# A change to a kernel

A Trainium2 kernel in Tile. Each change is traced through the code before it is run; then its result is given, and at the end why.

## The inputs

From the reference program:

~~~python
D_MODEL = 2048
BATCH = 1
SEQ = 512
DEPTH = 1
CHUNK = 64
LEFT_CHUNKS = 8
BAND = LEFT_CHUNKS + 1
N_HEADS = 16
HEAD_DIM = 64
ATTN_WIDTH = N_HEADS * HEAD_DIM
MAX_REL = 128
POOL_WINDOWS = (2, 4, 8, 16)
N_POOL_GROUPS = len(POOL_WINDOWS)
POOL_WIDTH = D_MODEL // 2
POOL_GROUP = POOL_WIDTH // N_POOL_GROUPS
IN_WIDTH = 3 * ATTN_WIDTH + POOL_WIDTH + 2 * D_MODEL
D_FF = ((8 * D_MODEL + 3 * 256 - 1) // (3 * 256)) * 256
EPS = 1e-6
NEG_INF = -1e30
kernel_name = "hybrid_chunk_attn_pool_gated_block"
_drawn_inputs = setup_inputs
def setup_inputs(seed: int = 0) -> dict:
    key = jax.random.key(seed)
    ks = jax.random.split(key, 16)
    f32 = jnp.float32
    def nrm(k, shape, fan_in):
        return jax.random.normal(k, shape, f32) * (fan_in ** -0.5)
    def gain(k, shape):
        return 1.0 + 0.02 * jax.random.normal(k, shape, f32)
    return {
        "x": jax.random.normal(ks[0], (BATCH, SEQ, D_MODEL), f32),
        "norm_mix": gain(ks[1], (DEPTH, D_MODEL)),
        "w_in": nrm(ks[2], (DEPTH, D_MODEL, IN_WIDTH), D_MODEL),
        "rel_bias": 0.1 * jax.random.normal(ks[3], (DEPTH, N_HEADS, 2 * MAX_REL + 1), f32),
        "pool_w": nrm(ks[4], (DEPTH, N_POOL_GROUPS, POOL_GROUP, POOL_GROUP), POOL_GROUP),
        "pool_scale": gain(ks[5], (DEPTH, POOL_WIDTH)),
        "w_branch_a": nrm(ks[6], (DEPTH, ATTN_WIDTH, D_MODEL), ATTN_WIDTH),
        "w_branch_b": nrm(ks[7], (DEPTH, POOL_WIDTH, D_MODEL), POOL_WIDTH),
        "w_out": nrm(ks[8], (DEPTH, D_MODEL, D_MODEL), D_MODEL),
        "norm_ffn": gain(ks[9], (DEPTH, D_MODEL)),
        "w_gate_up": nrm(ks[10], (DEPTH, D_MODEL, 2 * D_FF), D_MODEL),
        "w_down": nrm(ks[11], (DEPTH, D_FF, D_MODEL), D_FF),
        "norm_final": gain(ks[12], (D_MODEL,)),
    }
def setup_inputs(seed=0):
    import zlib
    import numpy as np
    out = dict(_drawn_inputs(seed))
    spreads = {}
    factors = {'norm_mix': 5.199,
     'rel_bias': 8.0,
     'pool_scale': 5.705,
     'norm_ffn': 14.193,
     'norm_final': 8.448}
    for name, (base, spread) in spreads.items():
        noise = np.random.default_rng([zlib.crc32(name.encode()), seed]).standard_normal(out[name].shape)
        drawn = base * np.exp(spread * noise) if base else spread * noise
        out[name] = __import__('jax').numpy.asarray(drawn.astype(out[name].dtype))
    for name, factor in factors.items():
        out[name] = (out[name] * factor).astype(out[name].dtype)
    return out
~~~

## The kernel

This version passes the check below. Parts that the changes do not touch are left out, as marked.

~~~python
import math
from collections import deque
from contextlib import ExitStack
import concourse.bass as bass
import concourse.tile as tile
from concourse import mybir
from concourse._compat import with_exitstack
from concourse.masks import make_identity
F32 = mybir.dt.float32
F32R = mybir.dt.float32r
AF = mybir.ActivationFunctionType
ALU = mybir.AluOpType
AX = mybir.AxisListType
P = 128
EPS = 1e-6
NEG_INF = -1e30
MAX_REL = 128
WINDOWS = (2, 4, 8, 16)
N_SLOTS = 31
N_SLOTS_B = 16
KU = 4
CU = 256
AHEAD = 3
SPLIT = 3
FIRST_CUTS = (2, 2, 4, 4, 4)
WARM = 7
PRODUCTS = ("P1", "P5", "P6", "P3", "P7", "P2", "P4")
NP = len(PRODUCTS)
NPAIR = 4
N_RAW2 = 6
N_C = 6
LOAD_AHEAD = 7
PAD_CONST, PAD_CONST1, PAD_SLOTS, PAD_RIGHT = 88, 64, 80, 120
T_BY_DMA = False
@with_exitstack
def hybrid_block_kernel(
    ctx: ExitStack,
    tc: tile.TileContext,
    x: bass.AP,
    norm_mix: bass.AP,
    w_in: bass.AP,
    rel_bias: bass.AP,
# ... lines 43 to 52 left out
):
    nc = tc.nc
    _, S, D = x.shape
    NT = S // P
    KD = D // P
    H = rel_bias.shape[1]
    AW = w_branch_a.shape[1]
    DH = AW // H
    KA = AW // P
    PWID = w_branch_b.shape[1]
    KB = PWID // P
    F = w_down.shape[1]
    KF = F // P
    assert S == 512 and DH == 64
    x = x[0]
    w_in, w_out, w_gate_up, w_down = w_in[0], w_out[0], w_gate_up[0], w_down[0]
    w_branch_a, w_branch_b, pool_w = w_branch_a[0], w_branch_b[0], pool_w[0]
    out = out[0]
    const = ctx.enter_context(tc.tile_pool(name="const", bufs=1))
    const.tile([P, PAD_CONST], F32, name="pad")
    stage = ctx.enter_context(tc.tile_pool(name="stage", bufs=1))
    early = ctx.enter_context(ExitStack())
    const1 = early.enter_context(tc.tile_pool(name="const1", bufs=1))
    const1.tile([P, PAD_CONST1], F32, name="pad1")
    slots = early.enter_context(tc.tile_pool(name="slots", bufs=N_SLOTS))
    xtiles = ctx.enter_context(ExitStack())
    padr = ctx.enter_context(tc.tile_pool(name="padr", bufs=1, side="right"))
    padr.tile([P, PAD_RIGHT], F32, name="pad2")
    xhl = xtiles.enter_context(tc.tile_pool(name="xhl", bufs=2 * KD, side="right"))
    early_ps = ctx.enter_context(ExitStack())
    psum = early_ps.enter_context(tc.tile_pool(name="psum", bufs=1, space=bass.MemoryType.PSUM))
    ctx.enter_context(tc.manual_schedule())
    serial = [0]
    def slot(dt=F32, name="t", pool=None):
        serial[0] += 1
        if pool is not None:
            return pool.tile([P, 512], dt, tag="b", name=f"{name}_{serial[0]}")
        return slots.tile([P, 512], dt, tag="t", name=f"{name}_{serial[0]}")
    def bank(kind):
        serial[0] += 1
        return psum.tile([P, 512], F32, tag=kind, name=f"ps{kind}_{serial[0]}", bufs=3 if kind == "d" else 5)
    mm = nc.tensor.matmul
    units = []
    def rows(w, r0, nk, c0, ncol):
        return w[r0:r0 + nk * P, c0:c0 + ncol].rearrange("(k p) c -> p k c", p=P)
    def add_panel(w, nk, c0, r0=0, cuts=None):
        k = 0
        for n in cuts or [KU] * (nk // KU):
            units.append((rows(w, r0 + k * P, n, c0, CU), n))
            k += n
        assert k == nk
    state = {"load": 0, "hi": 0, "lo": 0, "use": 0}
    raw_t, hi_t, lo_t, behind = {}, {}, {}, []
    def staged(kind, i, dt=F32R):
        return stage.tile([P, KU * CU], dt, tag=kind, name=f"{kind}{i}", bufs=AHEAD if kind == "raw" else SPLIT)
    def ku(t, nk):
        return t[:, :nk * CU].rearrange("p (k c) -> p k c", c=CU)
    def load_to(n):
        while state["load"] < min(n, len(units)):
            i = state["load"]
            ap, nk = units[i]
            raw_t[i] = staged("raw", i, F32)
            nc.sync.dma_start(ku(raw_t[i], nk), ap)
            state["load"] += 1
    def hi_to(n):
        while state["hi"] < min(n, len(units)):
            i = state["hi"]
            m = units[i][1] * CU
            load_to(i + 1)
            hi_t[i] = staged("hi", i)
            nc.scalar.activation(hi_t[i][:, :m], raw_t[i][:, :m], AF.Copy)
            state["hi"] += 1
    def lo_to(n):
        while state["lo"] < min(n, len(units)):
            i = state["lo"]
            m = units[i][1] * CU
            hi_to(i + 1)
            lo_t[i] = staged("lo", i)
            nc.vector.tensor_tensor(lo_t[i][:, :m], raw_t[i][:, :m], hi_t[i].bitcast(F32)[:, :m], op=ALU.subtract)
            del raw_t[i]
            state["lo"] += 1
    def next_unit():
        i = state["use"]
        state["use"] += 1
        ready = i + (SPLIT if i >= len(FIRST_CUTS) else 2)
        hi_to(ready)
        if i < len(FIRST_CUTS):
            lo_to(ready)
        else:
            behind.append(ready)
        load_to(ready + AHEAD - 1)
        nk = units[i][1]
        return ku(hi_t.pop(i), nk), ku(lo_t.pop(i), nk), nk
    active, waiting, later = [], deque(), []
    since = [99]
    spacing = [6]
    def step():
        now, later[:] = list(later), []
        for fn in now:
            fn()
        since[0] += 1
        if waiting and since[0] >= spacing[0]:
            active.append(waiting.popleft())
            since[0] = 0
        for g in list(active):
            if next(g, "end") == "end":
                active.remove(g)
        for n in behind:
            lo_to(n)
            load_to(n + AHEAD)
        behind.clear()
    def drain():
        while active or waiting or later:
            step()
    def product(ps, wh, wl, ah, al, start, stop):
        mm(ps, wl, ah, start=start, stop=False)
        mm(ps, wh, ah, start=False, stop=False)
        mm(ps, wh, al, start=False, stop=stop)
    def panel(nk, ah, al, evac, before=None, kind="d"):
        banks = [bank(kind), bank(kind)]
        k0, half = 0, 0
        while k0 < nk:
# ... lines 175 to 186 left out
            k0 += n
    def split(src, name, scale=None, pool=None):
        h = slot(F32R, name + "h", pool)
        l = slot(F32R, name + "l", pool)
        if scale is None:
            nc.scalar.activation(h, src, AF.Copy)
            later.append(lambda: nc.vector.tensor_tensor(l, src, h.bitcast(F32), op=ALU.subtract))
        else:
            nc.scalar.activation(h, src, AF.Copy, scale=scale)
            later.append(lambda: nc.vector.scalar_tensor_tensor(
                l, src, scale, h.bitcast(F32), op0=ALU.mult, op1=ALU.subtract))
        return h, l
    def newton(y, a, t):
        nc.vector.tensor_tensor(t, y, y, op=ALU.mult)
        nc.vector.tensor_tensor(t, t, a, op=ALU.mult)
        nc.vector.tensor_scalar(y, y, -0.5, None, op0=ALU.mult)
        nc.vector.scalar_tensor_tensor(y, t, -3.0, y, op0=ALU.add, op1=ALU.mult)
    NB = AW // CU
# ... lines 205 to 210 left out
    GA, GB = 3 * AW + PWID, 3 * AW + PWID + D
    x_cols = [(0, 128), (128, 128), (256, 256), (512, 512), (1024, 512), (1536, 512)]
    xpool = ctx.enter_context(ExitStack())
    xn_pool = xpool.enter_context(tc.tile_pool(name="xn", bufs=1, reuse_waits="tile"))
    xn = [xn_pool.tile([P, NT, n], F32, name=f"xn{c}") for c, (f0, n) in enumerate(x_cols)]
    grow = const1.tile([KD, P], F32, name="grow")
    grow2 = const1.tile([KD + KB, P], F32, name="grow2")
# ... lines 218 to 222 left out
    ident = const.tile([P, P], F32, name="ident")
    make_identity(nc, ident)
    warm = slot(mybir.dt.bfloat16, "warm")
    slots.tile([P, PAD_SLOTS], F32, tag="pad3", name="pad3", bufs=1)
# ... lines 227 to 230 left out
    BW = 640
# ... lines 232 to 236 left out
    for _ in range(WARM):
        mm(w_ps, warm[:, :P], warm, start=True, stop=True)
    gains = const.tile([P, 2 * KD + KB], F32, name="gains")
# ... lines 240 to 242 left out
    xt_dram = [tc.dram_tile([P, 512], F32, name=f"xt{k}_dram") for k in range(KD)]
    XH, XL = [None] * KD, [None] * KD
    def turn_x(k):
# ... lines 246 to 250 left out
        XH[k], XL[k] = (xhl.tile([P, 512], F32R, tag="x", name=f"x{n}{k}") for n in "hl")
# ... lines 252 to 255 left out
        nc.vector.tensor_tensor(XL[k], xt, XH[k].bitcast(F32), op=ALU.subtract)
        nc.gpsimd.dma_start(xt_dram[k], xt)
    ssq = const.tile([P, NT, len(x_cols)], F32, name="ssq")
    junk = const1.tile([P, 512], F32, name="junk")
    rstd = const.tile([P, NT], F32, name="rstd")
    r_bc = const1.tile([P, 512], F32, name="r_bc")
    small = const.tile([P, 2, NT], F32, name="small")
    def squares(c):
        for t in range(NT):
            nc.vector.tensor_tensor_reduce(out=junk[:, :x_cols[c][1]], in0=xn[c][:, t], in1=xn[c][:, t], scale=1.0,
                                           scalar=0.0, op0=ALU.mult, op1=ALU.add, accum_out=ssq[:, t, c:c + 1])
            if t % 2:
                yield
    def row_rstd(ss, y, a, tmp):
        nc.vector.tensor_reduce(a, ss, axis=AX.X, op=ALU.add)
        nc.vector.tensor_scalar(a, a, 1.0 / D, EPS, op0=ALU.mult, op1=ALU.add)
        nc.scalar.activation(y, a, AF.Sqrt)
        nc.vector.reciprocal(y, y)
        newton(y, a, tmp)
    def first_norm(then):
        yield
        yield
        for c in range(len(x_cols)):
            yield from squares(c)
        row_rstd(ssq, rstd, small[:, 0], small[:, 1])
        yield
# ... lines 282 to 285 left out
        ps = bank("a")
        nc.tensor.transpose(ps[:, :KD + KB], grow2, ident[:KD + KB, :KD + KB])
        nc.vector.tensor_copy(gains[:, KD:], ps[:, :KD + KB])
        yield
        yield from then()
    rb_dram = tc.dram_tile([H, BW], F32, name="rb_dram")
    last = 2 * MAX_REL
    nc.gpsimd.tensor_copy(rb_sb[:, last + 1:], rb_sb[:, last:last + 1].to_broadcast([H, 512 - last - 1]))
    nc.gpsimd.dma_start(rb_dram[:, :512], rb_sb)
    nc.gpsimd.dma_start(rb_dram[:, 512:], rb_sb[:, 512 - (BW - 512):])
    Q, K, KL, VS, YA = {}, {}, {}, {}, {}
    y_dram = {(b, j): tc.dram_tile([P, 512], F32, name=f"y{b}{j}_dram") for b in "ab" for j in range(KB)}
    LOHALF, HIHALF = slice(0, DH), slice(DH, 2 * DH)
    def evac_q(pair, ps):
        tmp = slot(F32, "qf")
        nc.vector.scalar_tensor_tensor(tmp, ps, 1.0 / math.sqrt(DH), r_bc, op0=ALU.mult, op1=ALU.mult)
        qa, qb = slot(F32R, "qa"), slot(F32R, "qb")
        nc.scalar.activation(qa[LOHALF], tmp[LOHALF], AF.Copy)
        nc.scalar.activation(qb[HIHALF], tmp[HIHALF], AF.Copy)
        def rest():
            nc.vector.tensor_tensor(qa[HIHALF], tmp[LOHALF], qa.bitcast(F32)[LOHALF], op=ALU.subtract)
            nc.vector.tensor_tensor(qb[LOHALF], tmp[HIHALF], qb.bitcast(F32)[HIHALF], op=ALU.subtract)
        later.append(rest)
        Q[2 * pair], Q[2 * pair + 1] = qa, qb
    def evac_k(pair, ps):
        tmp = slot(F32, "kf")
        nc.vector.tensor_tensor(tmp, ps, r_bc, op=ALU.mult)
        ka, kb, kl = slot(F32R, "ka"), slot(F32R, "kb"), slot(F32R, "kl")
        nc.scalar.activation(ka[LOHALF], tmp[LOHALF], AF.Copy)
        nc.scalar.activation(kb[HIHALF], tmp[HIHALF], AF.Copy)
        nc.scalar.activation(ka[HIHALF], tmp[LOHALF], AF.Copy)
        nc.scalar.activation(kb[LOHALF], tmp[HIHALF], AF.Copy)
        def rest():
            nc.vector.tensor_tensor(kl[LOHALF], tmp[LOHALF], ka.bitcast(F32)[LOHALF], op=ALU.subtract)
            nc.vector.tensor_tensor(kl[HIHALF], tmp[HIHALF], kb.bitcast(F32)[HIHALF], op=ALU.subtract)
        later.append(rest)
        K[2 * pair], K[2 * pair + 1] = ka, kb
        KL[pair] = kl
    def panel_v(i, pool):
        banks = [bank("d"), bank("d")]
        k0 = 0
        while k0 < KD:
            hi, lo, n = next_unit()
            for b in range(2):
                for k in range(n):
                    kk = k0 + k
                    for t in (2 * b, 2 * b + 1):
                        o = banks[b][:, (t % 2) * CU:(t % 2 + 1) * CU]
                        tok = slice(t * P, (t + 1) * P)
                        first = kk == 0 and t % 2 == 0
                        final = kk == KD - 1
                        mm(o, XH[kk][:, tok], hi[:, k], start=first, stop=False, skip_group_check=True)
                        mm(o, XH[kk][:, tok], lo[:, k], start=False, stop=False, skip_group_check=True)
                        mm(o, XL[kk][:, tok], hi[:, k], start=False, stop=final, skip_group_check=True)
                step()
                if k0 + n == KD:
                    for t in (2 * b, 2 * b + 1):
                        evac_v(i, t, banks[b][:, (t % 2) * CU:(t % 2 + 1) * CU], pool)
            k0 += n
    def evac_v(i, t, ps, pool):
        vs = slot(F32R, "vs", pool)
        v4 = vs.rearrange("p (h s d) -> p h s d", s=2, d=DH)
        p3 = ps.rearrange("p (h d) -> p h d", d=DH)
        r = rstd[:, t:t + 1]
        nc.scalar.activation(v4[:, :, 0], p3, AF.Copy, scale=r)
        later.append(lambda: nc.vector.scalar_tensor_tensor(
            v4[:, :, 1], p3, r, v4.bitcast(F32)[:, :, 0], op0=ALU.mult, op1=ALU.subtract))
        VS[i, t] = vs
    S_AT = {3: (0, 0), 2: (1, 0), 0: (1, 384), 1: (2, 0)}
    T_AT = {0: (0, 0), 1: (1, 0), 3: (1, 384), 2: (2, 0)}
    T_LEN = (512, 512, 256)
    def attention(h):
        i, pair, odd = h // (CU // DH), h // 2, h % 2
        hh = h % (CU // DH)
        hi_half = HIHALF if odd else LOHALF
        q, k, kl = Q.pop(h), K.pop(h), KL[pair]
        bias = slot(F32, "bias")
        nc.sync.dma_start(bias, bass.AP(tensor=rb_dram.tensor, offset=rb_dram.offset + h * BW + 1,
                                        ap=[[1, P], [1, 512]]))
        nc.gpsimd.memset(bias[0:64, 0:64], NEG_INF)
        stat = slots.tile([P, 4, NT], F32, tag="stat", name=f"stat{h}", bufs=3)
        mx, neg, den, inv = (stat[:, n] for n in range(4))
        ps = {}
        def scores(t):
            b, c = S_AT[t]
            if c == 0:
                ps[b] = bank("a")
            n = (t + 1) * P
            o = ps[b][:, c:c + n]
            tok = slice(t * P, (t + 1) * P)
            mm(o, q[:, tok], k[:, :n], start=True, stop=False)
            mm(o, q[hi_half, tok], kl[hi_half, :n], start=False, stop=True)
        sc = {}
        def biased(t):
            b, c = S_AT[t]
            if c == 0:
                sc[b] = slot(F32, "sc")
            n = (t + 1) * P
            nc.vector.tensor_tensor_reduce(out=sc[b][:, c:c + n], in0=ps[b][:, c:c + n],
                                           in1=bias[:, 0:n][:, ::-1], scale=1.0, scalar=-3.0e38,
                                           op0=ALU.add, op1=ALU.max, accum_out=mx[:, t:t + 1])
# ... lines 387 to 411 left out
        def turn(kt):
            b, c = T_AT[kt]
            if c == 0:
                tp[b] = bank("a")
            for t in range(kt, NT):
                sb, sc0 = S_AT[t]
                o = c + (t - kt) * P
                nc.tensor.transpose(tp[b][:, o:o + P], sc[sb][:, sc0 + kt * P:sc0 + (kt + 1) * P], ident)
        def parts_h(b):
            n = T_LEN[b]
            ph[b] = slot(F32R, "ph")
            nc.scalar.activation(ph[b][:, :n], tp[b][:, :n], AF.Copy)
        def parts_l(b):
            n = T_LEN[b]
            pl[b] = slot(F32R, "pl")
            nc.vector.tensor_tensor(pl[b][:, :n], tp[b][:, :n], ph[b].bitcast(F32)[:, :n], op=ALU.subtract)
        turn(0)
        yield
# ... lines 430 to 461 left out
    X_TURNS = {0: (2,), 1: (3,), 2: (4, 5), 3: (6, 7), 4: (8, 9), 5: (10, 11), 6: (12, 13), 7: (14, 15)}
    def turn_ahead(half):
        for k in X_TURNS.get(half, ()):
            turn_x(k)
    q0 = []
    def q0_evac():
        for m in range(2):
            evac_q(m, q0[m])
            yield
# ... lines 471 to 477 left out
    for i in range(NB):
        if i == 0:
# ... lines 480 to 484 left out
            mid = midpool.enter_context(tc.tile_pool(name="mid", bufs=N_SLOTS_B, reuse_waits="tile"))
        else:
            panel(KD, XH, XL, lambda oc, ps, i=i: evac_q(2 * i + oc, ps))
            panel(KD, XH, XL, lambda oc, ps, i=i: evac_k(2 * i + oc, ps))
        panel_v(i, mid)
        for h in range(CU // DH):
            waiting.append(attention(i * (CU // DH) + h))
    U = {}
    def evac_u(m, ps):
        U[m] = slot(F32, "u", mid)
        nc.vector.tensor_tensor(U[m], ps, r_bc, op=ALU.mult)
    inv_cnt = const1.tile([P, len(WINDOWS), 16], F32, name="inv_cnt")
# ... lines 497 to 499 left out
    def pooling(g):
        w = WINDOWS[g]
        pw = slot(F32, "pw")
        nc.sync.dma_start(pw.rearrange("p (k e) -> p k e", k=2), pool_w[g].rearrange("(k p) e -> p k e", p=P))
        pwh, pwl = split(pw, "pw")
        yield
        dh, dl = [], []
        for j in range(2):
            u = U.pop(2 * g + j)
            prev, sh = u, 1
            while sh < w:
                s = slot(F32, "s")
                nc.vector.tensor_tensor(s[:, sh:], prev[:, sh:], prev[:, :512 - sh], op=ALU.add)
                nc.vector.tensor_copy(s[:, :sh], prev[:, :sh])
                prev, sh = s, sh * 2
                yield
            d = slot(F32, "d")
            nc.vector.scalar_tensor_tensor(d[:, w:], prev[:, w:], 1.0 / w, u[:, w:], op0=ALU.mult, op1=ALU.subtract)
            nc.vector.tensor_tensor(d[:, :w], prev[:, :w], inv_cnt[:, g, :w], op=ALU.mult)
            nc.vector.tensor_tensor(d[:, :w], d[:, :w], u[:, :w], op=ALU.subtract)
            a, b = split(d, "d")
            dh.append(a)
# ... lines 522 to 524 left out
        for e in range(2):
# ... lines 526 to 530 left out
            yield
            yb = slot(F32, "yb")
            nc.scalar.activation(yb, ps, AF.Copy, scale=gains[:, 2 * KD + m:2 * KD + m + 1])
            nc.gpsimd.dma_start(y_dram["b", m], yb)
            yield
    late = ctx.enter_context(ExitStack())
    pools = {}
    righted = ctx.enter_context(ExitStack())
    def forms_pool(which, side):
        pools[which] = (righted if side == "right" else late).enter_context(
            tc.tile_pool(name=f"forms{which}", bufs=1, side=side, reuse_waits="tile"))
    def new_forms(which):
        serial[0] += 1
        return {p: pools[which].tile([P, NPAIR, 2, 256], F32R, tag=f"f{p}", name=f"f{p}_{serial[0]}") for p in PRODUCTS}
    live = [0]
    def new_half():
        while live[0] >= 2:
            yield
        live[0] += 1
        serial[0] += 1
        return pools["half"].tile([P, 2, 2, 512], F32, tag="h", name=f"half_{serial[0]}", bufs=2)
    building = [False]
    def build(forms, h, half):
        while building[0]:
            yield
        building[0] = True
        yield from build_forms(forms, h, half)
        live[0] -= 1
        building[0] = False
    def build_forms(forms, h, half):
        prs = slice(2 * h, 2 * h + 2)
        a11, a12 = half[:, :, 0, 0:256], half[:, :, 1, 0:256]
        a21, a22 = half[:, :, 0, 256:512], half[:, :, 1, 256:512]
        serial[0] += 1
        s = pools["half"].tile([P, 2, 256], F32, tag="s", name=f"s_{serial[0]}", bufs=1)
        s3 = pools["half"].tile([P, 2, 256], F32, tag="s3", name=f"s3_{serial[0]}", bufs=1)
        tt = nc.vector.tensor_tensor
        plan = [("P1", a11, 1), ("P5", s, 1), ("P7", s3, 1), ("P6", s, -1), ("P2", a12, 1), ("P3", s, 1), ("P4", a22, 1)]
        def low(p, src, sign):
            hi, lo = forms[p][:, prs, 0].bitcast(F32), forms[p][:, prs, 1]
            if sign > 0:
                tt(lo, src, hi, op=ALU.subtract)
            else:
                nc.vector.scalar_tensor_tensor(lo, src, -1.0, hi, op0=ALU.mult, op1=ALU.subtract)
        tt(s, a22, a21, op=ALU.subtract)
        tt(s3, a11, a21, op=ALU.subtract)
        for n, (p, src, sign) in enumerate(plan):
            nc.scalar.activation(forms[p][:, prs, 0], src, AF.Copy, scale=float(sign))
            if n:
                low(*plan[n - 1])
            if n == 2:
                tt(s, s, a11, op=ALU.add)
            elif n == 4:
                tt(s, s, a12, op=ALU.subtract)
            yield
        low(*plan[-1])
    def build_from(forms, tiles):
        hs = []
        for h in range(2):
            half = yield from new_half()
            for j in range(4):
                nc.sync.dma_start(half[:, j // 2, j % 2], tiles[4 * h + j])
            hs.append(half)
            yield
        for h in range(2):
            yield from build(forms, h, hs[h])
    def ctile():
        serial[0] += 1
        return cpools[-1].tile([P, 2, 512], F32, tag="c", name=f"c_{serial[0]}")
    def bank2(kind):
        serial[0] += 1
        if kind == "a":
            return ps2.tile([P, 512], F32, tag="a", name=f"psa_{serial[0]}", bufs=2)
        return ps2.tile([P, 2, 512], F32, tag=kind, name=f"ps{kind}_{serial[0]}", bufs=2 if kind == "x" else 1)
    jobs, wunits = [], []
    class Job:
        def __init__(self, w, k0, npair, c1, c2, forms, done, acc=None, preload=None):
            self.w, self.k0, self.npair, self.c, self.forms = w, k0, npair, (c1, c2), forms
            self.done, self.acc, self.preload = done, acc, preload
            self.base = len(wunits)
            self.nh = npair // 2
            jobs.append(self)
            for p in PRODUCTS:
                for h in range(self.nh):
                    wunits.append((self, p, h))
            self.raw = {}
        def quarter(self, s, f, h):
            r0 = (self.k0 + 4 * h) * P
            v = self.w[r0:r0 + 4 * P, self.c[f]:self.c[f] + 512]
            return v.rearrange("(k s p) c -> s p k c", s=2, p=P)[s]
        def at(self, p, h):
            return self.base + PRODUCTS.index(p) * self.nh + h
    loads = []
    def plan_loads():
        for j in jobs:
            for h in range(j.nh):
                loads.append((j.at("P1", h), j, "11", h))
                loads.append((j.at("P5", h) - (4 if T_BY_DMA else 0), j, "t1" if T_BY_DMA else "12", h))
                loads.append((j.at("P6", h), j, "22", h))
                if T_BY_DMA:
                    loads.append((j.at("P7", h) - 4, j, "t3", h))
                loads.append((j.at("P2", h), j, "21", h))
        loads.sort(key=lambda x: x[0])
    def rawtile(j, q, h):
        serial[0] += 1
        name = f"r{q}_{serial[0]}"
        if q == ("t1" if T_BY_DMA else "11"):
            t = stage.tile([P, KU * CU], F32, tag="raw", name=name, bufs=AHEAD)
        else:
            t = rawp.tile([P, KU * CU], F32, tag="r", name=name)
        j.raw[q, h] = t
        return t
    def wide(t):
        return t.rearrange("p (k c) -> p k c", c=512)
    def load2_to(n):
        while loads and loads[0][0] <= n:
            _, j, q, h = loads.pop(0)
            t = rawtile(j, q, h)
            s, f = {"11": (0, 0), "12": (0, 1), "21": (1, 0), "22": (1, 1), "t1": (0, 0), "t3": (1, 1)}[q]
            nc.sync.dma_start(wide(t), j.quarter(s, f, h))
            if q[0] == "t":
                nc.gpsimd.dma_start(wide(t), j.quarter(0, 1, h), accum_op=ALU.add)
    st2 = {"t": 0, "hi": 0, "lo": 0}
    def source(i):
        j, p, h = wunits[i]
        a = ("t1" if T_BY_DMA else "11") if p in ("P5", "P6") else "11"
        q = {"P1": "11", "P5": a, "P6": a, "P3": "22", "P7": "t3" if T_BY_DMA else "12", "P2": "21", "P4": "21"}[p]
        return j.raw[q, h]
# ... lines 659 to 674 left out
    def hi2_to(n):
        while st2["hi"] < min(n, len(wunits)):
            i = st2["hi"]
            t_to(i + 1)
            hi_t[-1 - i] = staged("hi", f"w{i}")
            nc.scalar.activation(hi_t[-1 - i], source(i), AF.Copy)
            st2["hi"] += 1
    def lo2_to(n):
        while st2["lo"] < min(n, len(wunits)):
            i = st2["lo"]
            hi2_to(i + 1)
            lo_t[-1 - i] = staged("lo", f"w{i}")
            nc.vector.tensor_tensor(lo_t[-1 - i], source(i), hi_t[-1 - i].bitcast(F32), op=ALU.subtract)
            st2["lo"] += 1
    TOK = (slice(0, P), slice(P, 2 * P))
# ... lines 690 to 715 left out
    def run_job(j):
        forms, o = j.forms, {}
        X, Y = bank2("x"), None
        for n, p in enumerate(PRODUCTS):
            if p in ("P5", "P2"):
                Y = bank2("y")
            ps = Y if p in ("P5", "P3", "P2") else X
            for h in range(j.nh):
                i = j.base + n * j.nh + h
                load2_to(i + LOAD_AHEAD)
                t_to(i + SPLIT + 1)
                hi2_to(i + SPLIT)
                lo2_to(i + SPLIT)
                hi, lo = wide(hi_t.pop(-1 - i)), wide(lo_t.pop(-1 - i))
                for t in range(2):
                    for k in range(2):
                        fh, fl = forms[p][:, 2 * h + k, 0, TOK[t]], forms[p][:, 2 * h + k, 1, TOK[t]]
                        first = p in ("P1", "P5", "P2") and h == 0 and k == 0
                        last = h == j.nh - 1 and k == 1
                        mm(ps[:, t], fh, lo[:, k], start=first, stop=False, skip_group_check=True)
                        mm(ps[:, t], fh, hi[:, k], start=False, stop=False, skip_group_check=True)
                        mm(ps[:, t], fl, hi[:, k], start=False, stop=last, skip_group_check=True)
                step()
                if h == j.nh - 1:
                    later.append(lambda p=p, ps=ps: evacuate(j, p, ps, o))
                    if j is jobs[-1] and p in ("P2", "P4"):
                        step()
    def tok2(ap, th, c0):
        return ap[th * 256:(th + 1) * 256, c0:c0 + 512].rearrange("(t p) c -> p t c", p=P)
    BLK = ("11", "12", "21", "22")
    x1p = {(p, b): tc.dram_tile([P, 2, 512], F32, name=f"x1p{p}{b}") for p in range(2) for b in BLK}
    x1d = {(p, b): tc.dram_tile([P, 2, 512], F32, name=f"x1d{p}{b}") for p in range(2) for b in BLK}
    ssq1 = const.tile([P, NT, 4], F32, name="ssq1")
    sq = const.tile([P, 512], F32, name="sq")
    r2 = const.tile([P, NT], F32, name="r2")
    fin = const.tile([P, 2, NT], F32, name="fin")
    def turned(src, th, half):
        for c2 in range(2):
            ps = bank2("a")
            for c in range(2):
                for t in range(2):
                    nc.tensor.transpose(ps[:, (2 * c + t) * P:(2 * c + t + 1) * P],
                                        src[:, t, (2 * c2 + c) * P:(2 * c2 + c + 1) * P], ident)
            yield
            o = half[:, c2, :, th * 256:(th + 1) * 256]
            nc.scalar.activation(o, ps.rearrange("p (s n) -> p s n", s=2), AF.Copy)
    def x1_squares(p, b, c):
        th, fb = int(b[0]) - 1, int(b[1]) - 1
        nc.gpsimd.dma_start(x1d[p, b], c)
        yield
        for t in range(2):
            nc.scalar.activation(sq, c[:, t], AF.Square,
                                 accum_out=ssq1[:, 2 * th + t, 2 * p + fb:2 * p + fb + 1])
            yield
    def turned_all(forms, fb, cs, m0=None):
        half = yield from new_half()
        for n in range(4):
            ps = bank2("a")
            for tt in range(NT):
                nc.tensor.transpose(ps[:, tt * P:(tt + 1) * P], cs[tt // 2][:, tt % 2, n * P:(n + 1) * P], ident)
            yield
            g = 1.0 if m0 is None else gains[:, m0 + n:m0 + n + 1]
            nc.scalar.activation(half[:, n // 2, n % 2], ps, AF.Copy, scale=g)
        yield from build(forms() , fb, half)
    def gu_of(p):
        if p not in gu_forms:
            gu_forms[p] = new_forms("AB"[p])
        return gu_forms[p]
    def wait_then(n, g):
        for _ in range(n):
            yield
        yield from g
    def in_turn(*gs):
        for g in gs:
            yield from g
    def o_done(kb, p):
        ready = {}
        def done(b, c):
            if kb == 0:
                nc.gpsimd.dma_start(x1p[p, b], c)
                return
            ready[b] = c
            active.append(wait_then(3 if b == "12" else 1, x1_squares(p, b, c)))
            if b[0] == "2":
                fb = int(b[1]) - 1
                cs = ready["1" + b[1]], c
                active.append(wait_then(2, turned_all(lambda: gu_of(p), fb, cs, KD + p * 8 + fb * 4)))
        return done
    gu_forms = {}
    zp = {(p, b): tc.dram_tile([P, 2, 512], F32, name=f"zp{p}_{b}") for p in range(4) for b in BLK}
    sg = {(f, p, th): tc.dram_tile([P, 2, 512], F32, name=f"sg{f}_{p}_{th}")
          for f in range(2) for p in range(4) for th in range(2)}
    td = {(p, b): tc.dram_tile([P, 2, 512], F32, name=f"t{p}_{b}") for p in range(2) for b in BLK}
    m_forms = {}
    branch_run = [0]
    def z_done(kb, p):
        def gate(b, c):
            th, f = int(b[0]) - 1, int(b[1]) - 1
            for t in range(2):
                nc.scalar.activation(c[:, t], c[:, t], AF.Sigmoid, scale=rstd[:, 2 * th + t:2 * th + t + 1])
                yield
            nc.gpsimd.dma_start(sg[f, p, th], c)
        def done(b, c):
            if kb == 0:
                nc.gpsimd.dma_start(zp[p, b], c)
            else:
                active.append(wait_then(2 if b == "12" else 0, gate(b, c)))
        return done
    def gated(which, p, b, c):
        s = ctile()
        nc.sync.dma_start(s, sg[which, 2 * p + int(b[1]) - 1, int(b[0]) - 1])
        yield
        yield
        nc.vector.tensor_tensor(c, c, s, op=ALU.mult)
    def b_done(p):
        def store_t(b, c):
            yield from gated(0, p, b, c)
            nc.gpsimd.dma_start(td[p, b], c)
        def done(b, c):
            active.append(store_t(b, c))
        return done
    def a_done(p):
        ready = {}
        def merge(b, c):
            yield from gated(1, p, b, c)
            nc.gpsimd.dma_start(c, td[p, b], accum_op=ALU.add)
            ready[b] = c
            if b[0] == "2":
                fb = int(b[1]) - 1
                yield
                yield
                yield from turned_all(lambda: m_forms[p] if p in m_forms else m_forms.setdefault(p, new_forms("AB"[p])),
                                      fb, (ready["1" + b[1]], c))
        def done(b, c):
            active.append(merge(b, c))
        return done
    def second_norm():
        row_rstd(ssq1, r2, fin[:, 0], fin[:, 1])
        yield
    NG = F // 512
    gp = {(p, b): tc.dram_tile([P, 2, 512], F32, name=f"gp{p}_{b}") for p in range(NG) for b in BLK}
    hid = {}
    def hidden(p, th, gate, up):
        for t in range(2):
            nc.scalar.activation(gate[:, t], gate[:, t], AF.Silu, scale=r2[:, 2 * th + t:2 * th + t + 1])
        yield
        for t in range(2):
            nc.vector.scalar_tensor_tensor(up[:, t], up[:, t], r2[:, 2 * th + t:2 * th + t + 1], gate[:, t],
                                           op0=ALU.mult, op1=ALU.mult)
            yield
        yield
        if p not in hid:
            hid[p] = yield from new_half()
        yield from turned(up, th, hid[p])
        if th == 1:
            yield from build_down(p)
    def g_done(kb, p):
        got = {}
        def done(b, c):
            if kb == 0:
                nc.gpsimd.dma_start(gp[p, b], c)
                return
            got[b] = c
            if b == "11":
                active.append(hidden(p, 0, got["11"], got["12"]))
            elif b == "21":
                active.append(hidden(p, 1, got["21"], got["22"]))
        return done
    d_forms = {}
    down_run = [0]
    gates_run = [0]
    def build_down(p):
        b, h = (p + 1) // 2, (p + 1) % 2 if p else 0
        last = b == n_down - 1
        while gates_run[0] < NG if last else down_run[0] < 2 * b:
            yield
        if b not in d_forms:
            d_forms[b] = new_forms("B" if last else "A")
        yield from build(d_forms[b], h, hid.pop(p))
    n_down = (NG + 1) // 2
    ssq2 = const.tile([P, NT, 4], F32, name="ssq2")
    r3 = const.tile([P, 2, NT], F32, name="r3")
    def d_done(b, p):
        def done(blk, c):
            if b < n_down - 1:
                nc.gpsimd.dma_start(x1d[p, blk], c, accum_op=ALU.add)
            else:
                last_done(p, blk, c)
        return done
    ys = {}
    FINAL = (1, "21")
    def last_done(p, blk, c):
        th, fb = int(blk[0]) - 1, int(blk[1]) - 1
        ys[p, blk] = y = c
        f0 = p * 1024 + fb * 512
        def rest():
            for t in range(2):
                col = ssq2[:, 2 * th + t, 2 * p + fb:2 * p + fb + 1]
                nc.scalar.activation(sq, y[:, t], AF.Square, accum_out=col)
                if (p, blk) != FINAL:
                    nc.vector.tensor_tensor(y[:, t], y[:, t], gf[:, f0:f0 + 512], op=ALU.mult)
                if p == 0 or fb:
                    yield
        def end():
            store(0, "v")
            rows(1)
            store(0, "s")
            store(1, "vs")
            yield
        if (p, blk) == (1, "11"):
            active.append(in_turn(rest(), rows_then(0)))
        elif (p, blk) == FINAL:
            active.append(in_turn(rest(), end()))
        else:
            active.append(wait_then(3 if blk == "12" else 0, rest()))
    def rows_then(th):
        rows(th)
        yield
    def rows(th):
        k = slice(2 * th, 2 * th + 2)
        row_rstd(ssq2[:, k], fin[:, 0, k], r3[:, 0, k], r3[:, 1, k])
    def store(th, engines):
        for t in range(2):
            for n in range(4):
                p, fb = n // 2, n % 2
                y = ys[p, BLK[2 * th + fb]][:, t]
                o = out[(2 * th + t) * P:(2 * th + t + 1) * P, n * 512:(n + 1) * 512]
                rr = fin[:, 0, 2 * th + t:2 * th + t + 1]
                last = (p, BLK[2 * th + fb]) == FINAL
                e = "v" if last or n == 3 or (n and not th) else "s"
                if e not in engines:
                    continue
                if last:
                    nc.vector.scalar_tensor_tensor(y, y, rr, gf[:, n * 512:(n + 1) * 512], op0=ALU.mult, op1=ALU.mult)
                elif e == "v":
# ... lines 951 to 953 left out
                (nc.sync if e == "v" else nc.scalar).dma_start(o, y)
    order = [("z", kb, p) for kb in range(2) for p in range(4)]
    order += [("b", 0, 0), ("b", 0, 1), ("a", 0, 0), ("a", 0, 1)]
    order += [("o", kb, p) for kb in range(2) for p in range(2)] + [("g", 0, p) for p in range(NG)]
    for p in range(NG):
        order.append(("g", 1, p))
        if p % 2 and p < NG - 2:
            order += [("d", p // 2, 0), ("d", p // 2, 1)]
    order += [("d", b, p) for b in (n_down - 2, n_down - 1) for p in range(2)]
    for what, b, p in order:
        if what == "z":
            acc = {k: zp[p, k] for k in BLK} if b else None
            Job(w_in, 8 * b, NPAIR, GB + p * 512, GA + p * 512, None, z_done(b, p), acc)
        elif what in "ab":
            w = w_branch_a if what == "a" else w_branch_b
            Job(w, 0, NPAIR, p * 1024, p * 1024 + 512, None, (a_done if what == "a" else b_done)(p))
        elif what == "o":
            acc = {k: tok2(x, int(k[0]) - 1, p * 1024 + (int(k[1]) - 1) * 512) for k in BLK}
            if b == 1:
                acc = {k: x1p[p, k] for k in BLK}
            Job(w_out, 8 * b, NPAIR, p * 1024, p * 1024 + 512, None, o_done(b, p), acc)
        elif what == "g":
            acc = {k: gp[p, k] for k in BLK} if b else None
            Job(w_gate_up, 8 * b, NPAIR, p * 512, F + p * 512, None, g_done(b, p), acc)
# ... lines 978 to 982 left out
    for n, i in enumerate(u_order):
        if n == len(u_order) - 1:
            load2_to(1)
            lo2_to(1)
        panel(KD, XH, XL, lambda oc, ps, i=i: evac_u(2 * i + oc, ps))
        active.append(pooling(i))
    lo2_to(2)
    XH = XL = None
    xtiles.close()
    forms_pool("A", "right")
    pools["half"] = righted.enter_context(tc.tile_pool(name="half", bufs=2, side="right", reuse_waits="tile"))
    z_forms = {0: new_forms("A")}
    active.append(build_from(z_forms[0], xt_dram[:8]))
    spacing[0] = 0
    drain()
    midpool.close()
    early.close()
    early_ps.close()
    forms_pool("B", "left")
    rawp = late.enter_context(tc.tile_pool(name="raw2", bufs=N_RAW2, reuse_waits="tile"))
    cpools = [late.enter_context(tc.tile_pool(name="c", bufs=N_C, reuse_waits="tile"))]
    ps2 = late.enter_context(tc.tile_pool(name="psum2", bufs=1, space=bass.MemoryType.PSUM, reuse_waits="tile"))
    y_forms = {}
    def build_y(which):
        y_forms[which] = new_forms("B" if which == "a" else "A")
        yield from build_from(y_forms[which], [y_dram[which, j] for j in range(KA)])
    def build_z1():
        z_forms[1] = new_forms("B")
        yield from build_from(z_forms[1], xt_dram[8:])
    load2_to(LOAD_AHEAD - 2)
    lo2_to(SPLIT - 1)
    for n, (what, b, p) in enumerate(order):
        j = jobs[n]
        if what == "z":
            if p == 0:
                active.append(build_y("b") if b else build_z1())
            j.forms = z_forms[b]
        elif what in "ab":
            if (what, p) == ("b", 0):
                active.append(build_y("a"))
            j.forms = y_forms[what]
        elif what == "o":
            j.forms = m_forms[b]
        elif what == "g":
            if (b, p) == (0, 0):
                active.append(wait_then(14, second_norm()))
            if b == 0:
                j.forms = gu_forms[0]
            else:
                j.forms = gu_forms[1]
        else:
            if b == n_down - 1 and p == 0:
                while active:
                    step()
                righted.close()
                ypool = late.enter_context(tc.tile_pool(name="y", bufs=8, reuse_waits="tile", side="right"))
                gf = ypool.tile([P, D], F32, name="gf", bufs=1)
                nc.gpsimd.dma_start(gf, bass.AP(tensor=norm_final.tensor, offset=norm_final.offset, ap=[[0, P], [1, D]]))
                cpools.append(ypool)
            j.forms = d_forms[b]
        run_job(j)
        down_run[0] += what == "d"
        gates_run[0] += (what, b) == ("g", 1)
    while active or later:
        step()
_INS = ["x", "norm_mix", "w_in", "rel_bias", "pool_w", "pool_scale", "w_branch_a", "w_branch_b",
        "w_out", "norm_ffn", "w_gate_up", "w_down", "norm_final"]
_OUT = (1, 512, 2048)
def kernel(**inputs):
    import numpy as np
    import concourse.bacc as bacc
    from concourse.bass_utils import run_bass_kernel_spmd
    nc = bacc.Bacc("TRN2", target_bir_lowering=False, num_devices=1, dynamic_dma_scratch_size=2048)
    arrays, args = {}, []
    for name in _INS:
        a = np.ascontiguousarray(inputs[name])
        arrays[f"in_{name}"] = a
        args.append(nc.dram_tensor(f"in_{name}", a.shape, mybir.dt.from_np(a.dtype), kind="ExternalInput").ap())
    args.append(nc.dram_tensor("out_0", _OUT, F32, kind="ExternalOutput").ap())
    with tile.TileContext(nc) as tc:
        hybrid_block_kernel(tc, *args)
    r = run_bass_kernel_spmd(nc, [arrays], core_ids=[0])
    return r.results[0]["out_0"]
~~~

## The check

Each version is built for the chip and then run in the instruction-level simulator with its race detector on. The run must end, and the outputs must be finite and agree with the reference within bounds. A version can fail by a data race, a semaphore race, a deadlock, NaN or inf, wrong values, a read of memory that it has not written, or a refusal by the build. The simulator fills memory that was never written with NaN and refuses most reads of bytes that still belong to an earlier tile. Tile gives a tile its slot at its first write; tiles of one tag take their slots in the order in which the code first writes them, while other ready work may be reordered; a deadlock over slots is found when the kernel is built. The race detector takes semaphore waits and drains, with what follows from them, as order. Queue order serves between TensorE's matmuls and transposes, except in the row-tile case below; on another engine it does not order a compute instruction's write after an earlier compute instruction's read, whatever the distance. It also counts as data races, when nothing orders them, two engines on one PSUM bank and 32-partition quadrant, reads included; two matmuls from different row tiles of one tiling mode into one bank and quadrant; and two Pool instructions in which different Q7 cores both read or both write the same 16 partitions, the cores being counted from each operand's start partition. A wait on an engine's compute instruction covers its earlier compute instructions. Most reads of SBUF or PSUM bytes last written under another tensor's name are refused, padding included.

## Change 1, to the kernel above

~~~diff
--- before.py
+++ after.py
@@ -30,6 +30,7 @@
 N_RAW2 = 6
 N_C = 6
 LOAD_AHEAD = 7
+A_WAIT = 4
 PAD_CONST, PAD_CONST1, PAD_SLOTS, PAD_RIGHT = 88, 64, 80, 120
 T_BY_DMA = False
 @with_exitstack
@@ -310,17 +311,18 @@
     def evac_k(pair, ps):
         tmp = slot(F32, "kf")
         nc.vector.tensor_tensor(tmp, ps, r_bc, op=ALU.mult)
-        ka, kb, kl = slot(F32R, "ka"), slot(F32R, "kb"), slot(F32R, "kl")
+        ka, kb, la, lb = (slot(F32R, n) for n in ("ka", "kb", "la", "lb"))
         nc.scalar.activation(ka[LOHALF], tmp[LOHALF], AF.Copy)
         nc.scalar.activation(kb[HIHALF], tmp[HIHALF], AF.Copy)
         nc.scalar.activation(ka[HIHALF], tmp[LOHALF], AF.Copy)
         nc.scalar.activation(kb[LOHALF], tmp[HIHALF], AF.Copy)
         def rest():
-            nc.vector.tensor_tensor(kl[LOHALF], tmp[LOHALF], ka.bitcast(F32)[LOHALF], op=ALU.subtract)
-            nc.vector.tensor_tensor(kl[HIHALF], tmp[HIHALF], kb.bitcast(F32)[HIHALF], op=ALU.subtract)
+            for half in (LOHALF, HIHALF):
+                nc.vector.tensor_tensor(la[half], tmp[LOHALF], ka.bitcast(F32)[LOHALF], op=ALU.subtract)
+                nc.vector.tensor_tensor(lb[half], tmp[HIHALF], kb.bitcast(F32)[HIHALF], op=ALU.subtract)
         later.append(rest)
         K[2 * pair], K[2 * pair + 1] = ka, kb
-        KL[pair] = kl
+        KL[2 * pair], KL[2 * pair + 1] = la, lb
     def panel_v(i, pool):
         banks = [bank("d"), bank("d")]
         k0 = 0
@@ -358,7 +360,7 @@
         i, pair, odd = h // (CU // DH), h // 2, h % 2
         hh = h % (CU // DH)
         hi_half = HIHALF if odd else LOHALF
-        q, k, kl = Q.pop(h), K.pop(h), KL[pair]
+        q, k, kl = Q.pop(h), K.pop(h), KL.pop(h)
         bias = slot(F32, "bias")
         nc.sync.dma_start(bias, bass.AP(tensor=rb_dram.tensor, offset=rb_dram.offset + h * BW + 1,
                                         ap=[[1, P], [1, 512]]))
@@ -374,7 +376,7 @@
             o = ps[b][:, c:c + n]
             tok = slice(t * P, (t + 1) * P)
             mm(o, q[:, tok], k[:, :n], start=True, stop=False)
-            mm(o, q[hi_half, tok], kl[hi_half, :n], start=False, stop=True)
+            mm(o, q[:, tok], kl[:, :n], start=False, stop=True)
         sc = {}
         def biased(t):
             b, c = S_AT[t]
@@ -842,8 +844,8 @@
             ready[b] = c
             if b[0] == "2":
                 fb = int(b[1]) - 1
-                yield
-                yield
+                for _ in range(A_WAIT):
+                    yield
                 yield from turned_all(lambda: m_forms[p] if p in m_forms else m_forms.setdefault(p, new_forms("AB"[p])),
                                       fb, (ready["1" + b[1]], c))
         def done(b, c):
~~~

### Trace

1. The diff, hunk by hunk.
 - `A_WAIT = 4`: a new constant.
 - `evac_k`: `kl` becomes `la` and `lb`, both [128, 512] F32R of tag "t" (31 slots). `rest` issues four VectorE subtractions instead of two. `KL` is keyed by head.
 - `attention`: `KL.pop(h)` replaces `KL[pair]`.
 - `scores`: the second matmul contracts over 128 partitions instead of 64, into the same "a" bank.
 - `merge` in `a_done`: the two `yield`s before `turned_all` become four. This touches "c" tiles (6), "half" tiles (2), the `building` flag and `m_forms`.

2. Names and writers in `evac_k`. `ka[LOHALF]` and `kb[HIHALF]` come from ScalarE before `rest` runs. `la[LOHALF]` and `la[HIHALF]` both receive `tmp[LOHALF] - ka[LOHALF]`. `lb` receives the odd head's remainder in both halves. All 128 partitions of `la` and `lb` are written before any score reads them, as `kl` was.
 Operands: both SBUF inputs of each subtraction start on the same partition (0 and 0, or 64 and 64), so the two-quadrant hang that the Trainium skill describes for VectorE does not apply. Only the output is in another half, as `qa[HIHALF]` from `tmp[LOHALF]` already is. Legal.

3. Is the wider product right? For an even head, `qa` holds q-high in partitions 0-63 and q-low in 64-127. `ka` holds k-high in both, `la` k-low in both. The first matmul gives (qh+ql)·kh and the second (qh+ql)·kl, so ql·kl is added, a small and correct term. For an odd head `qb` holds q-low in 0-63 and q-high in 64-127, and `lb` is k-low in both. Correct too. Both matmuls now use the full row span, write the same columns, and keep `start=True` on the first. Each head pops its own key once: heads 0..15 against pairs 0..7. This closes.

4. Slots of tag "t". Each pair holds one more tile, two more per panel of two pairs. Against that, `la` is freed at the even head's scores, where the shared `kl` lived to the odd head's. Attention's remaining temporaries and the first panel are partly left out, so the peak against 31 cannot be formed. A slot deadlock stays possible but is not shown.

5. The longer wait in `merge`. Question: are `m_forms[0]` still written, in code order, before job ("o", 0, 0) reads them? Each "a" and "o" job has 7 products × `nh` 2 = 14 units with one `step()` each. Call the last step of job ("a", 0, 0) S0. Job ("a", 0, 1) then runs S1..S14, and unit 0 of ("o", 0, 0) issues its matmuls after S14 and before S15. No extra step is taken between these jobs in the main loop.

6. When do the bottom blocks arrive? `evacuate` is left out, but products and forms bound it. P7 uses `s3 = a11 - a21` and P4 is `a22`. This is the Winograd scheme: block 22 needs P1+P6+P7+P5, and block 21 needs P1+P6+P7 and P4. `g_done` requires "22" in `got` when "21" arrives, and `FINAL = (1, "21")` makes 21 the last. P7 is units 8 and 9, the latter at step S-4. `later.append(... evacuate ...)` runs at S-3, so 22 arrives no earlier than S-3. P4 ends at S0, so 21 arrives no earlier than S1.

7. Block 22 (fb = 1) by hand, at its earliest. `active.append(merge(b, c))` inside the `later` functions means its first advance is in the same step.
 - S-3 and S-2: the two yields of `gated`.
 - S-1: multiply, accumulate DMA, `ready`, first of four yields. S0, S1, S2: the rest.
 - S3: `turned_all`; `live` is below 2, transposes for n = 0, yield. S4, S5, S6: n = 1, 2, 3.
 - S7: last activation, then `build`: `building[0]` becomes True, P1 high is written, yield. The plan has 7 entries, so the yields are at S7..S13.
 - S14: `low(*plan[-1])`, `building[0] = False`.

8. Block 21 (fb = 0).
 - S1, S2: `gated`. S3..S6: four yields. S7..S10: transposes (`live` goes to 2, allowed).
 - S11: `build` meets `while building[0]: yield`, and yields at S11, S12, S13.
 - S14: its generator stands after block 22's in `active`, so it sees the flag cleared in that same step. It writes P1 high for pairs 0-1 and yields.
 - S15: n = 1 writes P5 high, then `low(*plan[0])` writes P1 low for pairs 0-1.

9. The reader. Unit 0 of ("o", 0, 0) is P1, h = 0. It takes `fh, fl = forms[p][:, 2 * h + k, 0, TOK[t]], forms[p][:, 2 * h + k, 1, TOK[t]]`, so pairs 0 and 1, and issues `mm(ps[:, t], fl, hi[:, k], ...)` before S15. P1 low of pairs 0-1 is first written at S15. The code reads it before its writer exists, so no dependency can make the matmul wait.
 Those bytes lie in the new `m_forms[0]` tile of tag fP1 in pool "A", whose slot was taken at S7 by fb = 1's write. The bytes for pairs 0-1 were last written under `y_forms["b"]`, which used pool "A". The read is therefore of another tile's bytes, unwritten under this name.

10. Check against the passing count of two yields. Block 22 builds S5..S12. Block 21 reaches `build` at S9, waits to S12, writes P1 high at S12 and low at S13. The read before S15 is then in order, with one step to spare. Each extra yield delays both generators equally, and the second build is chained to the first, so two extra steps move P1 low from S13 to S15. A later delivery by `evacuate` would only worsen it.

11. Remaining places. `m_forms[1]` is read first by ("o", 1, 0), 28 steps after ("a", 0, 1) ends, so it has room. Its first write into pool "B" for block 22 comes at S21, after the last matmul of ("a", 0, 1) reads `y_forms["a"]`. Two "c" tiles are held two steps longer, for which no failure needs to be invoked.

12. Weighing. The key remainders and the wider matmul are sound. Slot growth is a possible deadlock without numbers. The read of P1 low for pairs 0-1 ahead of its write follows from the step counts on every schedule, because it is fixed by code order. The forecast is a refused read of bytes still belonging to an earlier tile.

Verdict before the run: it reads memory that it has not written, or goes out of bounds (chance of passing: 6 in 100).

### Result

The version read memory that it had not written, or went out of bounds.

~~~text
RuntimeError: Attempt to read data for sbuf tensor fP1_743_7909 (id: 1160) accessed memory that's potentially conflicting with
  - fP1_605_5713 (line 546, id: 824)
~~~

## Trying a fix

Steps 8 and 9 found it: `fP1_743_7909` is the `m_forms[0]` P1 tile, and `fP1_605_5713` is likely `y_forms["b"]`'s in pool "A". `A_WAIT = 4` set it off. The repair must hold job ("o", 0, 0) until both halves are built; left-out `evacuate` makes any shorter count fragile.

~~~diff
--- before.py
+++ after.py
@@ -810,4 +810,5 @@
     td = {(p, b): tc.dram_tile([P, 2, 512], F32, name=f"t{p}_{b}") for p in range(2) for b in BLK}
     m_forms = {}
+    m_built = [0, 0]
     branch_run = [0]
     def z_done(kb, p):
@@ -849,4 +850,5 @@
                 yield from turned_all(lambda: m_forms[p] if p in m_forms else m_forms.setdefault(p, new_forms("AB"[p])),
                                       fb, (ready["1" + b[1]], c))
+                m_built[p] += 1
         def done(b, c):
             active.append(merge(b, c))
@@ -1025,4 +1027,6 @@
             j.forms = y_forms[what]
         elif what == "o":
+            while m_built[b] < 2:
+                step()
             j.forms = m_forms[b]
         elif what == "g":
~~~

Both `merge` generators count only after `turned_all` has written every form, so the first matmul of ("o", 0, 0) follows P1 low in code. The added steps also advance the generators of ("a", 0, 1), whose pool "B" forms still start after its last matmul. The failing version got past the build, and no job takes "c" tiles during these steps, so a slot deadlock is unlikely. A hidden fault in left-out code is the remaining risk. Chance of passing: 87 in 100.

The patched version passed the check.

The run confirms that holding ("o", 0, 0) until both halves are built removes the refused read; no chip run was made. It cures, with more order than P1 needs: at the earliest arrivals S15 to S21 no longer overlap that job. The forecast's "no job takes "c" tiles during these steps" is false: `gated` calls `s = ctile()` there for ("a", 0, 1). `gu_forms`, and `d_forms` of every batch but the last, are still read without such a wait; before the last batch the code already runs `while active:` with `step()`.

## Why change 1 failed

The rule is Tile's: dependencies follow the order in which the instructions are written, so a matmul placed ahead of its writer cannot wait for it. Before the change only the step count protected these lines: with two yields and the earliest arrivals P1 low comes at S13, one step to spare. A chip would be harmed too (not run), since the matmul would take stale remainders.

The trace in hindsight. Steps 5 to 9 decided it, counting 14 steps per job and chaining the two builds through `building`; their counts hold when recounted, as do those of step 10. Step 11 counts two "c" tiles held longer, but each of the two delayed merges of a job holds two, which makes four; nothing followed from it. Steps 6 and 7 lean on `evacuate`, which is left out, but used only the earliest possible arrival. The message does not name `y_forms["b"]`, but step 9's naming follows from the order of the `new_forms` calls on pool "A". The slot doubt of step 4 is settled: a deadlock over slots is found when the kernel is built, and both the failing version and the patched version, with `la` and `lb`, were built. The patched version, which keeps `A_WAIT = 4`, also passed with the wider key product.

To carry over. When a change delays a generator that builds operands for a later job, count the steps to that job's first read, including any lock that chains one build behind another, and check whether the code waits for completion or only happens to be late enough.
